# A change to a kernel

A Trainium2 kernel in Tile. Each change is traced through the code before it is run; then its result is given, and at the end why.

## The inputs

From the reference program:

~~~python
D_MODEL = 1024
BATCH = 1
SEQ = 1024
DEPTH = 1
DEC_BATCH = 8
DEC_SEQ = 8
PAST_LEN = 2048
PAGE_SIZE = 128
GLA_HEADS = 4
GLA_DV = D_MODEL // 2 // GLA_HEADS
GLA_DK = GLA_DV // 2
GLA_RANK = 16
GLA_NORMALIZER = 16.0
GLA_CHUNK = 16
NSA_HEADS = 8
NSA_DH = (D_MODEL - GLA_HEADS * GLA_DV) // NSA_HEADS
NSA_KVH = 2
NSA_G = NSA_HEADS // NSA_KVH
CMP_STRIDE = 16
CMP_LEN = 2 * CMP_STRIDE
CMP_HIDDEN = 4 * NSA_DH
SLC_BLOCK = 64
SLC_TOPN = 16
SEL_FORCE = 1.0e4
WINDOW = 512
Q_BLOCK = 128
SLC_QBLOCK = 32
D_FF = 4 * D_MODEL
EPS = 1e-6
GLA_QK = GLA_HEADS * GLA_DK
GLA_V = GLA_HEADS * GLA_DV
NSA_Q = NSA_HEADS * NSA_DH
NSA_KV = 6 * NSA_KVH * NSA_DH
NSA_GATE = 3 * NSA_HEADS
IN_SIZES = (GLA_QK, GLA_QK, GLA_V, GLA_RANK, GLA_V, NSA_Q, NSA_KV, NSA_GATE)
D_IN = 2 * GLA_QK + 2 * GLA_V + GLA_RANK + NSA_Q + NSA_KV + NSA_GATE
kernel_name = 'hymba_gla_nsa_decoder_step'
~~~

The reference program's inputs, by name, type and shape:

~~~text
x_prompt: float32 [1, 1024, 1024]
x_sample: float32 [8, 8, 1024]
cache_kv: float32 [1, 160, 128, 4, 2, 64]
state_win: float32 [1, 8, 512, 2, 2, 64]
state_gla: float32 [1, 8, 4, 64, 128]
page_table: int32 [8, 16]
c_prompt: float32 [1, 1024]
c_sample: float32 [8, 1024]
norm_mix_pre: float32 [1, 1024]
norm_mix_post: float32 [1, 1024]
norm_ffn_pre: float32 [1, 1024]
norm_ffn_post: float32 [1, 1024]
w_ada: float32 [1, 1024, 6144]
b_ada: float32 [1, 6144]
w_in: float32 [1, 1024, 2856]
gla_w_gate: float32 [1, 16, 256]
gla_b_gate: float32 [1, 256]
gla_norm: float32 [1, 128]
cmp_pos: float32 [1, 2, 32, 64]
cmp_w1: float32 [1, 2, 32, 64, 256]
cmp_b1: float32 [1, 2, 256]
cmp_w2: float32 [1, 2, 256, 64]
cmp_b2: float32 [1, 2, 64]
w_out: float32 [1, 1024, 1024]
w_up: float32 [1, 1024, 4096]
w_down: float32 [1, 4096, 1024]
~~~

## The kernel

This version passes the check below. Parts that the changes do not touch are left out, as marked.

~~~python
from contextlib import ExitStack
from itertools import cycle, product
import numpy as np
import concourse.bass as bass
import concourse.tile as tile
from concourse import mybir
F32 = mybir.dt.float32
F32R = mybir.dt.float32r
I32 = mybir.dt.int32
AF = mybir.ActivationFunctionType
OP = mybir.AluOpType
AX = mybir.AxisListType
D = 1024
NP = 1024
NS = 64
NT = NP + NS
EPS = 1e-6
BIG = 1e30
SLOPES = [2.0 ** -(h + 1) for h in range(8)]
CHUNKS = [(0, 384, 384), (384, 384, 384), (768, 256, 320)]
TILES = [(128 * i, 128) for i in range(8)] + [(NP, NS)]
SW, SS = (8, 7, 5, 4), (8, 7, 5, 4)
H2 = [(0, 256), (256, 128), (384, 128), (512, 256), (768, 320)]
SAMPLE_WORK = 10 + 4 * 28
STEPS = (SAMPLE_WORK, 16)
PARTS = [(0, 256, 256), (256, 256, 256), (512, 256, 256), (768, 256, 320)]
def total(part):
    return 2 * sum(8 * t + 8 + 128 * min(t + 1, 5) + 128 * (t + 1) for t in (range(6) if part < 3 else (6, 7)))
def shape_constants():
    c = {}
    p = np.arange(128)
    c["ident"] = np.eye(128, dtype=np.float32)
    r = np.arange(-896, 128)
    d = p[:, None] - r[None, :]
    big = {}
    big["m_sel"] = np.where(d >= 0, -d, -BIG).astype(np.float32)
    d = p[:, None] - np.arange(128)[None, :] + 512
    big["m_old"] = np.where(d <= 512, -d, -BIG).astype(np.float32)
    r = np.arange(-56, 8)
    d = p[:, None] - 16 * r[None, :] - 31
    c["m_cmp"] = np.where(d >= 0, -d, -BIG).astype(np.float32)
    c["row_valid"] = (p >= 31).astype(np.float32)[:, None]
    c["nslope"] = np.tile(-np.array(SLOPES, np.float32)[None, :], (128, 1))
    qs = np.zeros((128, 4), np.float32)
    for j in range(4):
# ... lines 46 to 63 left out
def sample_constants():
# ... lines 65 to 67 left out
    sl = np.array(SLOPES, np.float32)[kvh * 4 + g]
    row = np.arange(128)
    lt = (t[None, :] == row[:, None]).astype(np.float32)
    lt[8] = 1
    c["l_t"] = lt
# ... lines 73 to 97 left out
    c["blk"] = np.tile(np.where(np.arange(34) < 32, 64.0 * np.arange(34) - 2048, 0)[None, :], (128, 1)).astype(np.float32)
# ... lines 99 to 105 left out
    c["tri33"] = np.tile((s[None, :] < s[:, None]).astype(np.float32).reshape(1, -1), (128, 1))
    forced = np.zeros((1, 34), np.float32)
    forced[0, [0, 31, 32]] = 1
    c["nforced"] = np.tile(1 - forced, (128, 1))
    c["fscore"] = np.tile(1e4 * forced, (128, 1))
    st = np.arange(127) * 16
    bs = np.arange(33) * 64
    ov = np.minimum(st[:, None] + 32, bs[None, :] + 64) - np.maximum(st[:, None], bs[None, :])
    mm = np.zeros((128, 34), np.float32)
    mm[:127, :33] = np.clip(ov, 0, None) / 32
    c["m_map"] = mm
    first = ("l_t", "r_cmp", "r_slc", "r_win", "r_new", "oh_tok", "zero", "s_slope", "s_nslope", "spare")
    c["spare"] = c["zero"]
    return {**{k: c[k] for k in first}, **{k: v for k, v in c.items() if k not in first}}
def constants():
    c, big = shape_constants()
    f, at = {}, {}
    for n, d in (("cst", c), ("cst2", sample_constants()), ("cst3", big)):
        f[n], at[n] = pack(d)
    return f, at
def pack(c):
    at, off = {}, 0
    for k, v in c.items():
        at[k] = (off, v.shape[1])
        off += v.shape[1]
    return np.ascontiguousarray(np.concatenate(list(c.values()), 1)), at
FCOLS = [0, 128, 256, 384] + [1040 + 128 * i for i in range(4)] + [1552 + 128 * i for i in range(4)] \
    + [2064, 2192, 2320, 2576]
def layouts(i):
    f = {}
    x = np.concatenate([i["x_prompt"][0], i["x_sample"].reshape(NS, D)], 0)
    f["xT"] = x.T.reshape(8, 128, NT).transpose(1, 0, 2)
    c = np.concatenate([i["c_prompt"], i["c_sample"]], 0)
    f["cT"] = c.T.reshape(8, 128, 9).transpose(1, 0, 2)
    f["w_ada"] = i["w_ada"][0].reshape(4, 2, 128, 12, 512).transpose(3, 0, 2, 1, 4)
    f["b_ada"] = i["b_ada"].reshape(48, 128).T
    w = i["w_in"][0].reshape(8, 128, 2856).transpose(1, 0, 2)
    f["w_f"] = np.stack([w[:, :, a:a + 128] for a in FCOLS])
    f["w_za"] = np.concatenate([w[:, :, 1024:1040], w[:, :, 2816:2856]], 2)
    f["w_v"] = w[:, :, 512:1024].reshape(128, 2, 4, 2, 256).transpose(3, 1, 0, 2, 4)
    wt = np.concatenate([w[:, :, 2448:2576], w[:, :, 2704:2832]], 2)
    f["w_t"] = wt.reshape(128, 2, 4, 256).transpose(1, 0, 2, 3)
    f["wg"] = np.concatenate([i["gla_w_gate"][0], i["gla_b_gate"]], 0)
    f["w_out"] = i["w_out"][0].reshape(8, 128, 8, 128).transpose(2, 1, 0, 3)
    f["w_up"] = i["w_up"][0].reshape(8, 128, 32, 128).transpose(2, 1, 0, 3)
    f["w_down"] = i["w_down"][0].reshape(8, 4, 128, 4, 256).transpose(0, 3, 2, 1, 4)
    f["cw1"] = i["cmp_w1"][0].reshape(2, 4, 4, 128, 256).transpose(0, 1, 3, 2, 4)
    f["cb1"] = i["cmp_b1"].reshape(1, 2, 256)
    w2 = i["cmp_w2"][0].reshape(2, 2, 128, 64).transpose(2, 0, 1, 3)
    f["cw2"] = np.concatenate([w2, w2], 3)
    norms = [i[n].reshape(8, 128).T for n in ("norm_mix_pre", "norm_mix_post", "norm_ffn_pre", "norm_ffn_post")]
    b2 = i["cmp_b2"][0]
    f["small"] = np.concatenate(
        norms + [i["gla_norm"].reshape(128, 1), np.concatenate([b2[0], b2[0]])[:, None],
                 np.broadcast_to(np.concatenate([b2[1], b2[1]])[None], (128, 128)),
                 i["cmp_pos"][0].reshape(2, 16, 128).transpose(2, 0, 1).reshape(128, 32)], 1)
# ... lines 162 to 173 left out
OUTS = {
# ... lines 175 to 177 left out
def assemble(o):
    y = o["yT"].transpose(2, 1, 0).reshape(NT, D)
    rows = np.concatenate([o["okT"].transpose(2, 0, 1), o["ov"][:, None]], 1).reshape(NT, 4, 2, 64)
    win = np.stack([o["kwT"].T, o["vw"]], 1).reshape(NT, 2, 2, 64)
    ws = np.stack([o["wsk"].transpose(0, 2, 1), o["wsv"]], 2).reshape(1, 8, 512, 2, 2, 64)
    gp = o["gp"].reshape(2, 64, 2, 128).transpose(2, 0, 1, 3).reshape(1, 1, 4, 64, 128)
    gs = o["gs"].reshape(2, 64, 8, 2, 128).transpose(2, 3, 0, 1, 4).reshape(1, 8, 4, 64, 128)
    out = (y[None, :NP], y[NP:].reshape(8, 8, D), rows[None, None, :NP], rows[NP:].reshape(1, 8, 8, 4, 2, 64),
           win[None, None, NP - 512:NP], ws, gp, gs)
    return tuple(np.ascontiguousarray(v) for v in out)
class Prog:
    def __init__(self, nc, tc, a, at, dbg=None):
        self.nc, self.tc, self.a, self.at, self.dbg = nc, tc, a, at, dbg
        self.n = 0
        self.pages = {}
        self.slots = cycle(["wr", "wh", "wl", "wr", "wh", "wl", "wr"])
    def t(self, pool, shape, dt=F32, tag=None, bufs=None):
        self.n += 1
        kw = {} if bufs is None else {"bufs": bufs}
        return pool.tile(list(shape), dt, name=f"{tag}_{self.n}", tag=tag, **kw)
    def bank(self, tag):
        return self.t(self.ps, [128, 512], F32, tag, {"mm": 2, "dn": 2, "g": 3, "av": 1}[tag])
    def page_load(self, out, src, i, eng=None):
        eng = eng or self.nc.sync
        q = self.pages.setdefault(eng.engine, [])
        with ExitStack() as st:
            if len(q) >= 8:
                st.enter_context(self.tc.issue_after(q[-8].ins))
            v = eng.value_load(self.pt[0:1, i:i + 1], min_val=0, max_val=159)
        q.append(eng.dma_start(out, src[bass.ds(v, 1)].rearrange("o p n -> p (o n)")))
    def dump(self, name, ap):
        if self.dbg is not None and name in self.dbg:
            self.nc.sync.dma_start(self.dbg[name], ap)
    def split(self, h, l, src, lo=None):
        self.nc.scalar.copy(h, src)
        (lo or self.nc.vector).tensor_tensor(l, src, h.bitcast(F32), op=OP.subtract)
    def mm3(self, out, lhs, rhs, start, stop):
        (ah, al), (bh, bl) = lhs, rhs
        mm = self.nc.tensor.matmul
        mm(out, ah, bh, start=start, stop=False)
        mm(out, ah, bl, start=False, stop=False)
        mm(out, al, bh, start=False, stop=stop)
    def wunit(self, src, n, m, lo=None):
        r, h, l = (self.t(self.wp, [128, 1024], dt, tag, bufs)[:, :n * m].rearrange("p (n m) -> p n m", n=n)
                   for dt, tag, bufs in ((F32, "wr", 3), (F32R, "wh", 2), (F32R, "wl", 2)))
        self.nc.sync.dma_start(r, src)
        self.split(h, l, r, lo)
        return h, l
    def raw_unit(self):
        tag = next(self.slots)
        dt, bufs = (F32, 3) if tag == "wr" else (F32R, 2)
        x = self.t(self.wp, [128, 1024], dt, tag, bufs)
        return x if dt is F32 else x.bitcast(F32)
    def feat_linear(self, src, m, xs):
        h, l = self.wunit(src, 8, m)
        for x in xs:
            n = x[0].shape[2]
            ps = self.bank("mm")[:m, :n]
            for k in range(8):
                self.mm3(ps, (h[:, k, :], l[:, k, :]), (x[0][:, k], x[1][:, k]), k == 0, k == 7)
            yield ps
    def tok_linear(self, src, xs):
        units = [self.wunit(src[u], 4, 256) for u in range(2)]
        for c0, w in TILES:
            x, o = next((x, c0 - b) for x, (b, _, n) in zip(xs, CHUNKS) if b <= c0 < b + n)
            ps = self.bank("mm")[:w, :256]
            for k in range(8):
                h, l = units[k // 4]
                self.mm3(ps, (x[0][:, k, o:o + w], x[1][:, k, o:o + w]), (h[:, k % 4, :], l[:, k % 4, :]),
                         k == 0, k == 7)
            yield ps
    def run(self):
        nc, tc, a = self.nc, self.tc, self.a
        with ExitStack() as st:
            en = st.enter_context
            self.ps = en(tc.tile_pool(name="ps", bufs=1, space=bass.MemoryType.PSUM))
            cp = self.cp = en(tc.tile_pool(name="cp", bufs=1))
            self.wp = en(tc.tile_pool(name="wp", bufs=1))
            self.tags = {}
            self.pt = self.t(cp, [1, 128], I32, "pt")
            nc.sync.dma_start(self.pt, a["pt"])
            self.cst = self.t(cp, a["cst"].shape, F32, "cst")
            self.small = self.t(cp, a["small"].shape, F32, "small")
            self.mhalf = self.t(cp, [128, 16], F32, "mhalf")
            nc.gpsimd.memset(self.mhalf, -0.5)
            self.ada = self.t(cp, [128, 6, 8, 10], F32, "ada")
            self.cmp_stack = ExitStack()
            cw = self.pool(self.cmp_stack, "cw", side="right")
            self.cw2h = self.t(cw, [128, 2, 2, 128], F32R, "cw2h")
            self.cw2l = self.t(cw, [128, 2, 2, 128], F32R, "cw2l")
            self.brow = self.t(cw, [3, 2, 256], F32, "brow")
            dr = en(tc.tile_pool(name="dr", bufs=1, space=bass.MemoryType.DRAM))
            self.kcs = self.t(dr, [8, 128, 128], F32, "kcs")
            self.vcs = self.t(dr, [8, 128, 128], F32, "vcs")
            self.x2d = self.t(dr, [128, 8, NT], F32, "x2d")
            self.h2d = {c0: [self.t(dr, [128, 8, w], F32R, f"h2d{c0}_{i}") for i in range(2)] for c0, w in H2}
            self.qns = self.t(cp, [128, 4, 64], F32, "qns")
            self.kn = [self.t(cp, [128, 64], F32, f"kn{b}") for b in range(2)]
            self.vn = [self.t(cp, [64, 128], F32, f"vn{b}") for b in range(2)]
            self.gates = self.t(cp, [128, 8, 24], F32, "gates")
            self.gates_s = self.t(cp, [64, 24], F32, "gates_s")
            self.qd = self.t(dr, [128, 4, NP], F32, "qd")
            self.kvd = self.t(dr, [4, 128, NT], F32, "kvd")
            self.cgd = self.t(dr, [128, 4, NT], F32, "cgd")
            self.vd = self.t(dr, [2, 8, 128, 128], F32, "vd")
            self.right, self.xs, self.stats = ExitStack(), [], []
            self.first_phase()
            self.main_phase()
    def C(self, name):
        o, n = self.at["cst"][name]
        return self.cst[:, o:o + n]
    def first_phase(self):
        nc, tc, a = self.nc, self.tc, self.a
        with ExitStack() as st:
# ... lines 292 to 297 left out
            def load_w1(kind):
                for u in range(4):
                    r = self.t(self.wp, [128, 1024], F32, "wr", 3).rearrange("p (n m) -> p n m", n=4)
                    nc.sync.dma_start(r, a["cw1"][kind, u])
                    self.split(w1h[:, kind, 4 * u:4 * u + 4], w1l[:, kind, 4 * u:4 * u + 4], r)
            def load_pages(b):
                raw = self.t(raws[1 - b % 2], [128, 16, 256], F32, "raw", 1)
                for g in range(16):
                    self.page_load(raw[:, g, :], a["cc"], b * 16 + g, nc.gpsimd if g % 2 else nc.sync)
                return raw
            load_w1(0)
            raw0 = load_pages(0)
            nc.sync.dma_start(self.small, a["small"])
            nc.sync.dma_start(self.cst, a["cst"])
            nc.sync.dma_start(self.brow[2:3], a["cb1"])
            load_w1(1)
            w2 = self.t(self.wp, [128, 1024], F32, "wr", 3)[:, :512].rearrange("p (a b c) -> p a b c", a=2, b=2)
            nc.sync.dma_start(w2, a["cw2"])
            self.split(self.cw2h, self.cw2l, w2)
            po = t([128, 2, 16, 2], "po", F32R)
            pos = self.small[:, 162:194].rearrange("p (k t) -> p k t", k=2)
            self.split(po[:, :, :, 0], po[:, :, :, 1], pos)
            bcol = t([128, 4, 2], "bcol")
            def hidden_bias(kind):
                ps = self.bank("dn")[:2, :256]
                for k in range(16):
                    nc.tensor.matmul(ps, po[:, kind, k, :], w1h[:, kind, k, :], start=k == 0, stop=False)
                    nc.tensor.matmul(ps, po[:, kind, k, :], w1l[:, kind, k, :], start=False, stop=k == 15)
                nc.vector.tensor_copy(self.brow[0:2, kind, :], ps)
                psb = self.bank("dn")[:, :4].rearrange("p (a b) -> p a b", a=2)
                for fh in range(2):
                    nc.tensor.matmul(psb[:, fh], self.brow[:, kind, fh * 128:(fh + 1) * 128],
                                     self.C("ones")[:3, :2], start=True, stop=True)
                nc.vector.tensor_copy(bcol[:, 2 * kind:2 * kind + 2], psb)
            cT = t([128, 8, 9], "cT")
            nc.sync.dma_start(cT, a["cT"])
            cs = t([128, 8, 32], "cs")
            nc.vector.memset(cs, 0.0)
            nc.scalar.activation(cs[:, :, :9], cT, AF.Silu)
            bada = t([128, 48], "bada")
            nc.sync.dma_start(bada, a["b_ada"])
            def ada_chunk(ch):
                ps = self.bank("dn")
                ws = []
                for u in range(4):
                    w = self.raw_unit().rearrange("p (k n) -> p k n", k=2)
                    nc.sync.dma_start(w, a["w_ada"][ch, u])
                    ws += [w[:, 0], w[:, 1]]
                for k in (6, 7, 4, 5, 2, 3, 0, 1):
                    j = slice(32 * (k % 4), 32 * (k % 4) + 32)
                    nc.tensor.matmul(ps[j], cs[:, k, :], ws[k], start=k >= 4, stop=k < 4)
                row = t([128, 512], "arow", bufs=2)
                nc.vector.tensor_copy(row, ps)
                pe = self.bank("dn").rearrange("p (k j n) -> p k n j", k=4, j=4)
                for k in range(4):
                    nc.tensor.transpose(pe[:, k].rearrange("p n j -> p j n"), row[:, 128 * k:128 * k + 128], self.C("ident"))
                kind, k0 = divmod(ch, 2)
                dst = self.ada[:, kind, 4 * k0:4 * k0 + 4, :9]
                s = t([128, 4, 9], "asum", bufs=2)
                nc.vector.tensor_reduce(s, pe[:, :, :9], axis=AX.X, op=OP.add)
                bias = bada[:, 4 * ch:4 * ch + 4, None].to_broadcast([128, 4, 9])
                g = {1: 0, 2: 8, 4: 16, 5: 24}.get(kind)
                if g is None:
                    nc.vector.tensor_tensor(dst, s, bias, op=OP.add)
                else:
                    gain = self.small[:, g + 4 * k0:g + 4 * k0 + 4, None].to_broadcast([128, 4, 9])
                    nc.vector.tensor_tensor(s, s, bias, op=OP.add)
                    nc.vector.scalar_tensor_tensor(dst, s, 1.0 if kind in (1, 4) else 0.0, gain,
                                                   op0=OP.add, op1=OP.mult)
            def compress(b):
                raw = load_pages(b) if b else raw0
                for kind in range(2):
                    if b == 0:
                        hidden_bias(kind)
                    xh = t([128, 16, 130], "xh", F32R, 2)
                    xl = t([128, 16, 130], "xl", F32R, 2)
                    nc.vector.memset(xh[:, :, 128:130].bitcast(F32), 0.0)
                    nc.vector.memset(xl[:, :, 128:130].bitcast(F32), 0.0)
                    src = raw[:, :, kind * 128:(kind + 1) * 128].rearrange("p g (j c) -> p j g c", c=8)
                    self.split(xh[:, :, :128].rearrange("p j (g c) -> p j g c", c=8),
                               xl[:, :, :128].rearrange("p j (g c) -> p j g c", c=8), src)
                    hh = t([128, 2, 256], "hh", F32R, 1)
                    hl = t([128, 2, 256], "hl", F32R, 1)
                    for fh in range(2):
                        ps = self.bank("mm")[:, :256]
                        i = 0
                        for s in range(2):
                            for jp in range(8):
                                k = s * 8 + jp
                                f = slice(fh * 128, (fh + 1) * 128)
                                self.mm3(ps, (w1h[:, kind, k, f], w1l[:, kind, k, f]),
                                         (xh[:, 2 * jp:2 * jp + 2, s:s + 128], xl[:, 2 * jp:2 * jp + 2, s:s + 128]),
                                         k == 0, k == 15)
                        hid = t([128, 256], "hid", bufs=2)
                        nc.scalar.activation(hid, ps, AF.Silu, bias=bcol[:, kind * 2 + fh, 0:1])
                        nc.vector.tensor_copy(hh[:, fh], hid)
                        nc.vector.tensor_tensor(hl[:, fh], hid, hh[:, fh].bitcast(F32), op=OP.subtract)
                    if kind == 0:
                        ps = self.bank("g")[:, :256]
                        for fh in range(2):
                            self.mm3(ps, (self.cw2h[:, 0, fh], self.cw2l[:, 0, fh]), (hh[:, fh], hl[:, fh]),
                                     fh == 0, fh == 1)
                        kc = t([128, 128], "kc", bufs=2)
                        for h in range(2):
                            nc.vector.tensor_scalar(kc[h * 64:(h + 1) * 64], ps[h * 64:(h + 1) * 64, h * 128:(h + 1) * 128],
                                                    self.small[h * 64:(h + 1) * 64, 33:34], None, op0=OP.add)
                        nc.gpsimd.dma_start(self.kcs[b], kc)
                    else:
                        ps = self.bank("g")
                        for h in range(2):
                            for fh in range(2):
                                self.mm3(ps[:, h * 64:(h + 1) * 64],
                                         (hh[:, fh, h * 128:(h + 1) * 128], hl[:, fh, h * 128:(h + 1) * 128]),
                                         (self.cw2h[:, 1, fh, :64], self.cw2l[:, 1, fh, :64]), fh == 0, fh == 1)
                        vc = t([128, 128], "vc", bufs=2)
                        nc.vector.tensor_tensor(vc, ps[:, :128], self.small[:, 34:162], op=OP.add)
                        nc.gpsimd.dma_start(self.vcs[b], vc)
            for b in range(8):
                if 4 <= b < 7:
                    with ExitStack() as st2:
                        self.stats.append(self.pre_stats(self.pool(st2, "pre", side="right"), b - 4))
                if b == 7:
                    top.close()
                    self.hidden(0)
                    with ExitStack() as st2:
                        self.pre_norm(self.pool(st2, "pre", side="right"), 0, self.stats[0], 3)
                compress(b)
                for ch in range(2 * b, min(12, 2 * b + 2)):
                    ada_chunk(ch)
    def hidden(self, i):
        c0, npr, n = CHUNKS[i]
        hp = self.pool(self.right, f"hT{c0}", side="right")
        self.xs.append(tuple(self.t(hp, [128, 8, n], F32R, f"hT{k}") for k in range(2)))
    def sum_squares(self, pool, acc, pieces, bufs=2, tag="sq", eng=None):
        for k, p in enumerate(pieces):
            if k == 0:
                self.nc.scalar.activation(acc, p, AF.Square)
            else:
                sq = self.t(pool, [128, acc.shape[1]], F32, tag, bufs)
                self.nc.scalar.activation(sq, p, AF.Square)
                (eng or self.nc.vector).tensor_tensor(acc, acc, sq, op=OP.add)
    def rstd(self, pool, accs, n, count, tag="g"):
        r = self.t(pool, [128, len(accs) * -(-n // 128)], F32, "rs_r", 2)
        self.rstd_rows(pool, r, accs, n, count, tag)
        return self.rstd_spread(r, len(accs), n, tag)
    def rstd_rows(self, pool, r, accs, n, count, tag):
        nc = self.nc
        tiles = [(c, min(128, n - c)) for c in range(0, n, 128)]
        m = len(accs) * len(tiles)
        ss = self.bank(tag)[:, :2 * m].rearrange("p (m b) -> p m b", b=2)
# ... lines 448 to 453 left out
        full = n // 128
        for w, sel in ((128, slice(0, full)), (64, slice(full, None))):
            if w * (full < len(tiles) if w == 64 else full) == 0:
                continue
            v = lambda y: y.rearrange("p (i j) -> p i j", i=len(accs))[:w, :, sel]
            nc.vector.tensor_scalar(v(ms), v(ss[:, :, 0]), 1.0 / count, EPS, op0=OP.mult, op1=OP.add)
        nc.gpsimd.tensor_tensor(r, ms, self.mhalf[:, :m], op=OP.pow)
    def rstd_spread(self, r, k, n, tag):
        tiles = [(c, min(128, n - c)) for c in range(0, n, 128)]
        ps = self.bank(tag)[:, :k * n]
        for i in range(k):
            for j, (c, w) in enumerate(tiles):
                x = i * len(tiles) + j
                self.nc.tensor.matmul(ps[:, n * i + c:n * i + c + w], r[:w, x:x + 1].to_broadcast([w, 128]),
                                      self.C("ident")[:w, :w], start=True, stop=True)
        return ps
    def scaled(self, out, x, r, k, npr, n, mul):
        nc, ada = self.nc, self.ada
        nc.vector.scalar_tensor_tensor(out[:, :npr], x[:, :npr], ada[:, mul, k, 0:1], r[:, :npr], op0=OP.mult, op1=OP.mult)
        if n > npr:
            nc.vector.tensor_tensor(out[:, npr:n], x[:, npr:n], r[:, npr:n], op=OP.mult)
            self.per_sequence(out, out, k, npr, n, mul, OP.mult)
    def per_sequence(self, out, x, k, npr, n, i, op):
        v = lambda y: y[:, npr:n].rearrange("p (b t) -> p b t", t=8)
        self.nc.vector.tensor_tensor(v(out), v(x), self.ada[:, i, k, 1:9, None].to_broadcast([128, 8, 8]), op=op)
    def normed(self, h, l, u, x, r, k, npr, n, mul, add):
        nc = self.nc
        self.scaled(u, x, r, k, npr, n, mul)
        b = self.ada[:, add, k, 0:1]
        nc.scalar.activation(h[:, :npr], u[:, :npr], AF.Identity, bias=b)
        nc.vector.scalar_tensor_tensor(l[:, :npr], u[:, :npr], b, h[:, :npr].bitcast(F32), op0=OP.add, op1=OP.subtract)
        if n > npr:
            self.per_sequence(u, u, k, npr, n, add, OP.add)
            self.split(h[:, npr:n], l[:, npr:n], u[:, npr:n])
    def pool(self, st, name, **kw):
        return st.enter_context(self.tc.tile_pool(name=name, bufs=1, reuse_waits="tile", **kw))
    def main_phase(self):
        nc, tc, a = self.nc, self.tc, self.a
        ffn = ExitStack()
        with ExitStack() as top:
# ... lines 494 to 525 left out
            scores_pool, att = self.attention(kvs)
            between, work, done = self.sample(), 0, 0
            wouts, wouts2 = ExitStack(), ExitStack()
            catns = {}
# ... lines 530 to 563 left out
    def ffn_inputs(self, pool, ci):
        c0, _, n = CHUNKS[ci]
        return self.t(pool, [128, 8, n], F32R, "fh"), self.t(pool, [128, 8, n], F32R, "fl")
    def ffn_loads(self, x, ci):
        c0, _, n = CHUNKS[ci]
        for o, w in H2:
            if c0 <= o < c0 + n:
                for y, d in zip(x, self.h2d[o]):
                    self.nc.sync.dma_start(y[:, :, o - c0:o - c0 + w].bitcast(F32), d.bitcast(F32))
    def load_x(self, pool, i, k, bufs):
        c0, npr, n = CHUNKS[i]
        xt = self.t(pool, [128, 384], F32, "xt", bufs)[:, :n]
        self.nc.sync.dma_start(xt, self.a["xT"][:, k, c0:c0 + n])
        return xt
    def pre_stats(self, pool, i):
        n = CHUNKS[i][2]
        acc = self.t(pool, [128, 384], F32, "acc", 1)[:, :n]
        self.sum_squares(pool, acc, (self.load_x(pool, i, k, 3) for k in range(8)))
        out = self.t(self.cp, [128, 3], F32, f"r{i}")
        self.rstd_rows(pool, out, [acc], n, D, "av")
        return out
    def pre_norm(self, pool, i, r, bufs):
        npr, n = CHUNKS[i][1:]
        r = self.rstd_spread(r, 1, n, "av")
        for k in range(8):
            xt = self.load_x(pool, i, k, bufs)
            u = self.t(pool, [128, 384], F32, "sq", 2)[:, :n]
            self.normed(self.xs[i][0][:, k], self.xs[i][1][:, k], u, xt, r, k, npr, n, 1, 0)
    def project_gla(self, pool, xs):
# ... lines 593 to 595 left out
        for cis in (slice(0, 1), slice(1, 3)):
            F = lambda i: zip(self.feat_linear(a["w_f"][i], 128, xs[cis]), CHUNKS[cis])
# ... lines 598 to 603 left out
                    nc.tensor.transpose(pg[:w, (c0 + o) // 128], gt[:, o:o + w], self.C("ident")[:24, :24])
# ... lines 605 to 617 left out
    def project_gate(self, pool, xs):
        nc, a = self.nc, self.a
        for cis, i in product((slice(1, 3), slice(0, 1)), range(4)):
            for ps, (c0, npr, n) in zip(self.feat_linear(a["w_f"][4 + i], 128, xs[cis]), CHUNKS[cis]):
                e = self.t(pool, [128, 384], F32, "st", 2)[:, :n]
                nc.scalar.activation(e, ps, AF.Tanh, scale=0.5)
                nc.vector.scalar_tensor_tensor(e, e, 1.0, ps, op0=OP.add, op1=OP.mult)
                cat = self.catg[:, i, c0:c0 + n]
                nc.vector.scalar_tensor_tensor(cat, e, 0.5, cat, op0=OP.mult, op1=OP.mult)
                nc.gpsimd.dma_start(self.cgd[:, i, c0:c0 + n], cat)
    def project_q(self, pool, xs):
        nc, a = self.nc, self.a
        for i in range(4):
            for ps, (c0, npr, n) in zip(self.feat_linear(a["w_f"][8 + i], 128, xs), CHUNKS):
                s = self.t(pool, [128, 384], F32, "st", 2)[:, :n]
                nc.scalar.mul(s, ps, self.C("qscale")[:, i:i + 1])
                nc.gpsimd.dma_start(self.qd[:, i, c0:c0 + npr], s[:, :npr])
                if n > npr:
                    nc.vector.tensor_copy(self.qns[:, i], s[:, npr:])
    def project_kv(self, pool, xs):
        nc, a = self.nc, self.a
        F = lambda i: zip(self.feat_linear(a["w_f"][i], 128, xs), CHUNKS)
        stage = lambda n: self.t(pool, [128, 384], F32, "st", 2)[:, :n]
        for kind in range(4):
# ... lines 642 to 651 left out
        for (c0, w), ps in zip(TILES, self.tok_linear(a["w_t"], xs)):
# ... lines 653 to 679 left out
    def gla(self, st):
# ... lines 681 to 691 left out
        for i in range(8):
# ... lines 693 to 701 left out
            B = t([128, 2, 138], "B")
# ... lines 703 to 711 left out
            E = t([128, 2, 9, 8], "E")
# ... lines 713 to 716 left out
            BE = t([128, 2, 9], "BE", 2)
# ... lines 718 to 732 left out
            for p in range(2):
                KI = t([128, 8, 8, 16], "KI", 2)
# ... lines 735 to 765 left out
                nc.tensor.transpose(pt[:, c], o[:, c], self.C("ident"))
# ... lines 767 to 769 left out
                nc.tensor.transpose(pk[:, p], ko[:, p].rearrange("p a b -> p (a b)"), self.C("ident"))
# ... lines 771 to 784 left out
    def gla_sample(self, pool):
# ... lines 786 to 808 left out
        QB = t([128, 2, 2, 64], "QB8")
# ... lines 810 to 817 left out
        A = t([64, 4, 64], "A8")
# ... lines 819 to 839 left out
            nc.tensor.transpose(pk[:, p], eo[:, p], self.C("ident"))
        KT = t([128, 2, 128], "kt8", 1, F32R)
# ... lines 842 to 861 left out
    def keys_values(self, st):
# ... lines 863 to 868 left out
        with ExitStack() as st2:
# ... lines 870 to 872 left out
            M = 2 * nb
# ... lines 874 to 897 left out
                    nc.tensor.transpose(pt[:, f], e[:, f * 128:(f + 1) * 128], self.C("ident")[:M, :M])
# ... lines 899 to 939 left out
    def gate(self, S, r, e):
        if e == 2:
            self.nc.scalar.mul(S, S, r)
        else:
            (self.nc.vector if e else self.nc.gpsimd).tensor_scalar(S, S, r, 0.0, op0=OP.mult, op1=OP.add)
    def attention(self, st):
# ... lines 946 to 951 left out
        def scores_pool(p):
            nonlocal sp
            sp = p
        m_sel, m_old, m_cmp = big[:, :1024], big[:, 1024:], self.C("m_cmp")
        def tile_attention(tt, c0):
            q32 = t([128, 4, 128], "q32", 2)
            nc.sync.dma_start(q32, self.qd[:, :, 128 * tt:128 * tt + 128])
            QS = t([128, 4, 2, 128], "QS", 2, F32R)
# ... lines 960 to 973 left out
            for kvh in range(2):
                av = self.bank("av")
                first = True
                for br, vb, k0, pieces in branches:
                    K = self.KC[:, kvh] if vb is None else self.KK[vb][:, kvh, :, k0:]
# ... lines 979 to 982 left out
                    S = [self.t(sp, [128, shape], F32, tag, bufs)[:, :width] for _ in range(4)]
# ... lines 984 to 1008 left out
                    for c in range(0, width, 128):
                        cw = min(128, width - c)
                        V = self.VC[:cw, kvh] if vb is None else self.VV[:, (k0 + c) // 128, vb, kvh]
                        pt = self.bank("g")[:cw]
                        for g in range(4):
                            nc.tensor.transpose(pt[:, 128 * g:128 * g + 128], S[g][:, c:c + cw], self.C("ident"))
# ... lines 1015 to 1027 left out
    def sample_select(self, keep, pool):
        nc = self.nc
        t = lambda shape, tag, bufs=1, dt=F32: self.t(pool, shape, dt, tag, bufs)
        C = self.C2
# ... lines 1032 to 1054 left out
        PC = self.PC = self.t(keep, [128, 4, 128], F32, "PC")
# ... lines 1056 to 1064 left out
            nc.tensor.transpose(pt[:, 128 * pr:128 * pr + 128], PC[:, pr], self.C("ident"))
# ... lines 1066 to 1093 left out
    def load_tables(self, keep, t):
        nc, a = self.nc, self.a
        n = self.at["cst2"]["spare"][0] + 1
        self.cst2 = t(list(a["cst2"].shape), "cst2")
        nc.sync.dma_start(self.cst2, a["cst2"])
        self.cstr = self.t(keep, [128, n], F32R, "cstr")
        nc.vector.tensor_copy(self.cstr[:, :n - 4], self.cst2[:, :n - 4])
        self.cols = self.t(keep, [128, 4], F32, "cols")
        nc.vector.tensor_copy(self.cols, self.cst2[:, n - 4:n])
    def R2(self, name):
        o, n = self.at["cst2"][name]
        return self.cstr[:, o:o + n]
    def C2(self, name):
        o, n = self.at["cst2"][name]
        i = o - self.at["cst2"]["zero"][0]
        return self.cols[:, i:i + 1] if 0 <= i < 4 else self.cst2[:, o:o + n]
    def scores(self, ps, pr, keys, lt, rt):
        mm = self.nc.tensor.matmul
        mm(ps, lt, rt, start=True, stop=False)
        for b2 in range(2):
            mm(ps, self.Q[:, pr, b2], keys(b2), start=False, stop=b2 == 1)
    def softmax(self, S, mx, sm):
        nc = self.nc
        nc.vector.tensor_tensor(mx, mx, self.C2("s_nslope"), op=OP.mult)
        nc.scalar.activation(S, S, AF.Exp, scale=self.C2("s_slope"), bias=mx, accum_out=sm)
        nc.vector.tensor_scalar(sm, sm, 1e-30, None, op0=OP.max)
        nc.vector.reciprocal(sm, sm)
    def add_max(self, out, ps, tab, prev, mx):
        self.nc.vector.tensor_tensor_reduce(out=out, in0=ps, in1=tab, op0=OP.add, op1=OP.max, scale=1.0,
                                            scalar=-3e38 if prev is None else prev, accum_out=mx)
    def sample_attention(self, pool):
        nc, a, C = self.nc, self.a, self.C2
        t = lambda shape, tag, bufs=1, dt=F32: self.t(pool, shape, dt, tag, bufs)
        slots = cycle(["", "su", "", "", "", "su", "", "", ""])
        def unit():
            return t([128, 1024], "su", 2) if next(slots) else self.raw_unit()
        def load_pages(pr, q):
            us = []
            for b2 in range(2):
                u = unit().rearrange("p (g n) -> p g n", g=4)
                for g in range(4):
                    self.page_load(u[:, g], a["ckv"], (2 * pr + b2) * 16 + 4 * q + g, nc.gpsimd if g % 2 else nc.sync)
                us.append(u)
            return us
        def weigh(out, P, items, first, last):
            k = len(items)
            w = P.shape[1] // k
            pt = self.bank("mm")[:w, :128 * k]
            for g in range(k):
                nc.tensor.transpose(pt[:, 128 * g:128 * g + 128], P[:, w * g:w * g + w], self.C("ident"))
            PT = t([128, 512], "PT", 2)[:w, :128 * k]
            nc.scalar.copy(PT, pt)
            for g, v in enumerate(items):
                for o, x in v:
                    n = int(np.prod(x.shape[1:]))
                    nc.tensor.matmul(out[:, o:o + n], PT[:, 128 * g:128 * g + 128], x,
                                     start=first and g == 0, stop=last and g == k - 1 and x is v[-1][1])
        lt = self.R2("l_t")[:9]
        zero = C("zero")
        pair = lambda x: [(0, x[:, None, :].to_broadcast([64, 2, 128]))]
        for pr in range(4):
            mx, sm = t([128, 3], "mxs", 2), t([128, 2], "sms", 2)
# ... lines 1156 to 1164 left out
            W = t([128, 576], "Ws", 1)
            ps = self.bank("mm")
            self.scores(ps, pr, lambda b2: wk[:, b2], lt, self.R2("r_win")[:9])
            self.add_max(W[:, :512], ps, zero.to_broadcast([128, 512]), None, mx[:, 0:1])
            ps = self.bank("mm")[:, :64]
            self.scores(ps, pr, lambda b2: self.kn[1], *new)
            self.add_max(W[:, 512:], ps, zero.to_broadcast([128, 64]), mx[:, 0:1], mx[:, 2:3])
            yield 4
            self.softmax(W, mx[:, 2:3], sm[:, 1:2])
            nc.vector.tensor_tensor(sm[:, 1:2], sm[:, 1:2], self.G[:, pr, 2:3], op=OP.mult)
            nc.vector.tensor_scalar(W, W, sm[:, 1:2], None, op0=OP.mult)
            po = self.bank("mm").rearrange("p (a n) -> p a n", a=2)
            weigh(po[:, 1], self.PC[:, pr], [[(0, vc.rearrange("p b c -> p (b c)"))]], True, False)
            yield 1
            weigh(po[:, 1], W[:, :512], [[(0, wv[:, :, g])] for g in range(4)], False, False)
            weigh(po[:, 1], W[:, 512:], [pair(self.vn[1])], False, True)
            yield 2
            S = t([128, 2112], "Ss", 1)
            pen = self.pen[:, pr]
            for q in range(4):
                ps = self.bank("mm")
                self.scores(ps, pr, lambda b2: pages[q][b2][:, :, :128], lt,
                            self.R2("r_slc")[:9, None, :].to_broadcast([9, 8, 64]))
                self.add_max(S[:, 512 * q:512 * q + 512].rearrange("p (b i) -> p b i", i=64),
                             ps.rearrange("p (b i) -> p b i", i=64),
                             pen[:, 8 * q:8 * q + 8, None].to_broadcast([128, 8, 64]),
                             mx[:, 0:1] if q else None, mx[:, 0:1])
                yield 2
            ps = self.bank("mm")[:, :64]
            self.scores(ps, pr, lambda b2: self.kn[0], *new)
            self.add_max(S[:, 2048:], ps, pen[:, 32:33].to_broadcast([128, 64]), mx[:, 0:1], mx[:, 1:2])
            self.softmax(S, mx[:, 1:2], sm[:, 0:1])
            nc.vector.tensor_tensor(sm[:, 0:1], sm[:, 0:1], self.G[:, pr, 1:2], op=OP.mult)
            yield 3
            weigh(po[:, 0], S[:, 2048:], [pair(self.vn[0])], True, False)
            for q in range(4):
                items = [[(128 * b2, pages[q][b2][:, g, 128:]) for b2 in range(2)] for g in range(4)]
                weigh(po[:, 0], S[:, 512 * q:512 * q + 512], items, False, q == 3)
                yield 2
            O = t([128, 64], "O", 1)
            for b2 in range(2):
                for h in range(2):
                    s = slice(64 * b2 + 32 * h, 64 * b2 + 32 * h + 32)
                    c = slice(128 * b2 + 64 * h, 128 * b2 + 64 * h + 64)
                    nc.vector.tensor_scalar(O[s], po[s, 0, c], sm[s, 0:1], None, op0=OP.mult)
                    nc.vector.tensor_tensor(O[s], O[s], po[s, 1, c], op=OP.add)
            pt = self.bank("mm")[:64, :128]
            nc.tensor.transpose(pt, O, self.C("ident"))
            for par in range(2):
                for b2 in range(2):
                    src = pt.rearrange("p (b h g r t) -> p b r (h g) t", b=2, h=2, g=2, r=2)[:, b2, par]
                    c = (2 * pr + b2) * 8
                    nc.scalar.copy(self.cats[64 * par:64 * par + 64, :, c:c + 8], src)
            yield 1
    def sample(self):
        keep_stack = ExitStack()
        keep = self.pool(keep_stack, "keep", side="right")
        with ExitStack() as st:
            yield from self.sample_select(keep, self.pool(st, "sel", side="right"))
        with ExitStack() as st:
            yield from self.sample_attention(self.pool(st, "sat", side="right"))
        keep_stack.close()
    def wout_inputs(self, pool, catn, tok0, npr, n):
        t = lambda shape, tag, bufs=1, dt=F32: self.t(pool, shape, dt, tag, bufs)
        bufs = 2 if tok0 < 512 else 1
        x = t([128, 8, n], "cth", bufs, F32R), t([128, 8, n], "ctl", bufs, F32R)
        for k in range(8):
            if k < 4:
                cg = t([128, n], "xt", 2)
                self.nc.sync.dma_start(cg, self.cgd[:, k, tok0:tok0 + n])
                self.split(x[0][:, k], x[1][:, k], cg)
            else:
                self.split(x[0][:, k, :npr], x[1][:, k, :npr], catn[:, k - 4])
                if n > npr:
                    self.split(x[0][:, k, npr:], x[1][:, k, npr:], self.cats[:, k - 4])
        return x
    def wout(self, xs, x2s):
        for d in range(8):
            for ps, x2 in zip(self.feat_linear(self.a["w_out"][d], 128, xs), x2s):
                self.nc.scalar.copy(x2[:, d], ps)
                yield 1
    def wout_norms(self, pool, bank, x2, tok0, npr, n):
        nc, a = self.nc, self.a
# ... lines 1248 to 1251 left out
        for d in range(8):
# ... lines 1253 to 1256 left out
            nc.vector.tensor_tensor(x2[:, d], u, xt, op=OP.add)
        nc.gpsimd.dma_start(self.x2d[:, :, tok0:tok0 + n], x2)
        self.sum_squares(pool, acc, (x2[:, d] for d in range(8)), 2, "u")
        r = self.rstd(pool, [acc], n, D, bank)
# ... lines 1261 to 1264 left out
        for c0, w in H2:
            o = c0 - tok0
            if 0 <= o < n:
                for i in range(2):
                    nc.gpsimd.dma_start(self.h2d[c0][i].bitcast(F32), x[i][:, :, o:o + w].bitcast(F32))
    def ffn(self, st, x):
        nc, a = self.nc, self.a
# ... lines 1272 to 1278 left out
        t = lambda shape, tag, bufs=1, dt=F32: self.t(pool, shape, dt, tag, bufs)
        def up(ch, cis):
            out = {ci: [] for ci in cis}
            for f in range(4):
                w = self.wunit(a["w_up"][4 * ch + f], 8, 128, nc.gpsimd if cis == (0,) and f % 2 else None)
                for ci in cis:
                    n = CHUNKS[ci][2]
                    ps = self.bank("mm")[:, :n]
                    for k in range(8):
                        self.mm3(ps, (w[0][:, k], w[1][:, k]), (x[ci][0][:, k], x[ci][1][:, k]), k == 0, k == 7)
# ... lines 1289 to 1294 left out
            return out
        def down(ch, d2, hids):
            w = self.wunit(a["w_down"][ch, d2], 4, 256, nc.gpsimd if 0 in hids and len(hids) == 1 and ch < 2 and d2 % 2 else None)
            for dd in range(2):
                d = 2 * d2 + dd
                m = slice(128 * dd, 128 * dd + 128)
                for ci, hl in hids.items():
                    c0, npr, n = CHUNKS[ci]
                    ps = self.bank("dn")[:, :n]
                    for f in range(4):
                        self.mm3(ps, (w[0][:, f, m], w[1][:, f, m]), hl[f], f == 0, f == 3)
                    o = fo[ci][:, d]
                    if ch == 0:
                        nc.scalar.copy(o, ps)
                    else:
                        nc.vector.tensor_tensor(o, o, ps, op=OP.add)
        def out_norm(fo, c0, npr, n):
            acc = t([128, 384], "acc", 1)[:, :n]
            xts = []
            for d in range(8):
                xts.append(t([128, 384], "xt", 8)[:, :n])
                nc.sync.dma_start(xts[d], self.x2d[:, d, c0:c0 + n])
            self.sum_squares(pool, acc, (fo[:, d] for d in range(8)), 2, "sq", nc.gpsimd if c0 < 768 else None)
            for d in range(8):
                nc.scalar.mul(fo[:, d, :npr], fo[:, d, :npr], self.ada[:, 5, d, 0:1])
                if n > npr:
                    self.per_sequence(fo[:, d], fo[:, d], d, npr, n, 5, OP.mult)
            r = self.rstd(pool, [acc], n, D)
            for d in range(8):
                u = us(n)
                nc.vector.tensor_tensor(u, fo[:, d], r, op=OP.mult)
                (nc.gpsimd if d % 2 == 0 else nc.vector).tensor_tensor(xts[d], u, xts[d], op=OP.add)
                (nc.scalar if d % 2 else nc.sync).dma_start(a["yT"][:, d, c0:c0 + n], xts[d])
        for ch, cis in ((0, (0,)), (1, (0,)), (0, (1,)), (0, (2,)), (1, (1,2))):
            hids = up(ch, cis)
            for d2 in range(4):
                down(ch, d2, hids)
        for ch in range(2, 7):
# ... lines 1333 to 1340 left out
INS = ["cst", "small", "pt", "xT", "cT", "w_ada", "b_ada", "w_f", "w_za", "w_v", "w_t", "wg", "w_out", "w_up",
       "w_down", "cw1", "cb1", "cw2", "cc", "ckv", "swk", "swv", "sg", "cst2", "cst3"]
def kernel(**inputs):
# ... lines 1344 to 1350 left out
    for n in INS:
        a[n] = nc.dram_tensor(n, arrays[n].shape, mybir.dt.from_np(arrays[n].dtype), kind="ExternalInput").ap()
    for n, shape in OUTS.items():
        a[n] = nc.dram_tensor(n, shape, F32, kind="ExternalOutput").ap()
# ... lines 1355 to 1358 left out
TC = {"schedule_with_timeline_sim": True}
~~~

## The check

Each version is built for the chip and then run in the instruction-level simulator with its race detector on. The run must end, and the outputs must be finite and agree with the reference within bounds. A version can fail by a data race, a semaphore race, a deadlock, NaN or inf, wrong values, a read of memory that it has not written, or a refusal by the build. The simulator fills memory that was never written with NaN and refuses most reads of bytes that still belong to an earlier tile. Tile gives a tile its slot at its first write; tiles of one tag take their slots in the order in which the code first writes them, while other ready work may be reordered; a deadlock over slots is found when the kernel is built.

## Change 1, to the kernel above

~~~diff
--- before.py
+++ after.py
@@ -1,5 +1,5 @@
 from contextlib import ExitStack
-from itertools import cycle, product
+from itertools import cycle, islice, product
 import numpy as np
 import concourse.bass as bass
 import concourse.tile as tile
@@ -21,7 +21,7 @@
 TILES = [(128 * i, 128) for i in range(8)] + [(NP, NS)]
 SW, SS = (8, 7, 5, 4), (8, 7, 5, 4)
 H2 = [(0, 256), (256, 128), (384, 128), (512, 256), (768, 320)]
-SAMPLE_WORK = 10 + 4 * 28
+SAMPLE_WORK = 10 + 4 * 28 + 8 * 3
 STEPS = (SAMPLE_WORK, 16)
 PARTS = [(0, 256, 256), (256, 256, 256), (512, 256, 256), (768, 256, 320)]
 def total(part):
@@ -137,7 +137,7 @@
     f["xT"] = x.T.reshape(8, 128, NT).transpose(1, 0, 2)
     c = np.concatenate([i["c_prompt"], i["c_sample"]], 0)
     f["cT"] = c.T.reshape(8, 128, 9).transpose(1, 0, 2)
-    f["w_ada"] = i["w_ada"][0].reshape(4, 2, 128, 12, 512).transpose(3, 0, 2, 1, 4)
+    f["w_ada"] = i["w_ada"][0].reshape(2, 4, 128, 12, 2, 256).transpose(3, 4, 0, 2, 1, 5).reshape(12, 4, 128, 4, 256)
     f["b_ada"] = i["b_ada"].reshape(48, 128).T
     w = i["w_in"][0].reshape(8, 128, 2856).transpose(1, 0, 2)
     f["w_f"] = np.stack([w[:, :, a:a + 128] for a in FCOLS])
@@ -261,6 +261,8 @@
             self.mhalf = self.t(cp, [128, 16], F32, "mhalf")
             nc.gpsimd.memset(self.mhalf, -0.5)
             self.ada = self.t(cp, [128, 6, 8, 10], F32, "ada")
+            self.cs = self.t(cp, [128, 8, 9], F32, "cs")
+            self.bada = self.t(cp, [128, 48], F32, "bada")
             self.cmp_stack = ExitStack()
             cw = self.pool(self.cmp_stack, "cw", side="right")
             self.cw2h = self.t(cw, [128, 2, 2, 128], F32R, "cw2h")
@@ -331,39 +333,8 @@
                 nc.vector.tensor_copy(bcol[:, 2 * kind:2 * kind + 2], psb)
             cT = t([128, 8, 9], "cT")
             nc.sync.dma_start(cT, a["cT"])
-            cs = t([128, 8, 32], "cs")
-            nc.vector.memset(cs, 0.0)
-            nc.scalar.activation(cs[:, :, :9], cT, AF.Silu)
-            bada = t([128, 48], "bada")
-            nc.sync.dma_start(bada, a["b_ada"])
-            def ada_chunk(ch):
-                ps = self.bank("dn")
-                ws = []
-                for u in range(4):
-                    w = self.raw_unit().rearrange("p (k n) -> p k n", k=2)
-                    nc.sync.dma_start(w, a["w_ada"][ch, u])
-                    ws += [w[:, 0], w[:, 1]]
-                for k in (6, 7, 4, 5, 2, 3, 0, 1):
-                    j = slice(32 * (k % 4), 32 * (k % 4) + 32)
-                    nc.tensor.matmul(ps[j], cs[:, k, :], ws[k], start=k >= 4, stop=k < 4)
-                row = t([128, 512], "arow", bufs=2)
-                nc.vector.tensor_copy(row, ps)
-                pe = self.bank("dn").rearrange("p (k j n) -> p k n j", k=4, j=4)
-                for k in range(4):
-                    nc.tensor.transpose(pe[:, k].rearrange("p n j -> p j n"), row[:, 128 * k:128 * k + 128], self.C("ident"))
-                kind, k0 = divmod(ch, 2)
-                dst = self.ada[:, kind, 4 * k0:4 * k0 + 4, :9]
-                s = t([128, 4, 9], "asum", bufs=2)
-                nc.vector.tensor_reduce(s, pe[:, :, :9], axis=AX.X, op=OP.add)
-                bias = bada[:, 4 * ch:4 * ch + 4, None].to_broadcast([128, 4, 9])
-                g = {1: 0, 2: 8, 4: 16, 5: 24}.get(kind)
-                if g is None:
-                    nc.vector.tensor_tensor(dst, s, bias, op=OP.add)
-                else:
-                    gain = self.small[:, g + 4 * k0:g + 4 * k0 + 4, None].to_broadcast([128, 4, 9])
-                    nc.vector.tensor_tensor(s, s, bias, op=OP.add)
-                    nc.vector.scalar_tensor_tensor(dst, s, 1.0 if kind in (1, 4) else 0.0, gain,
-                                                   op0=OP.add, op1=OP.mult)
+            nc.scalar.activation(self.cs, cT, AF.Silu)
+            nc.sync.dma_start(self.bada, a["b_ada"])
             def compress(b):
                 raw = load_pages(b) if b else raw0
                 for kind in range(2):
@@ -422,8 +393,38 @@
                     with ExitStack() as st2:
                         self.pre_norm(self.pool(st2, "pre", side="right"), 0, self.stats[0], 3)
                 compress(b)
-                for ch in range(2 * b, min(12, 2 * b + 2)):
-                    ada_chunk(ch)
+                for ch in range(2 * b, min(4, 2 * b + 2)):
+                    self.ada_chunk(ch, "dn")
+    def ada_chunk(self, ch, tag):
+        nc, a = self.nc, self.a
+        x = self.raw_unit()
+        row, s = x[:, :512], x[:, 512:548].rearrange("p (k n) -> p k n", k=4)
+        cs = x[:, 576:832].rearrange("p (k n) -> p k n", k=8)
+        nc.gpsimd.memset(cs, 0.0)
+        nc.gpsimd.tensor_copy(cs[:, :, :9], self.cs)
+        ps = self.bank(tag)
+        for u in range(4):
+            w = self.raw_unit().rearrange("p (k n) -> p k n", k=4)
+            nc.sync.dma_start(w, a["w_ada"][ch, u])
+            f, kh = divmod(u, 2)
+            for k in range(4):
+                nc.tensor.matmul(ps[32 * k:32 * k + 32, 256 * f:256 * f + 256], cs[:, 4 * kh + k, :], w[:, k],
+                                 start=kh == 0, stop=kh == 1)
+        nc.vector.tensor_copy(row, ps)
+        pe = self.bank(tag).rearrange("p (k j n) -> p k n j", k=4, j=4)
+        for k in range(4):
+            nc.tensor.transpose(pe[:, k].rearrange("p n j -> p j n"), row[:, 128 * k:128 * k + 128], self.C("ident"))
+        kind, k0 = divmod(ch, 2)
+        dst = self.ada[:, kind, 4 * k0:4 * k0 + 4, :9]
+        nc.vector.tensor_reduce(s, pe[:, :, :9], axis=AX.X, op=OP.add)
+        bias = self.bada[:, 4 * ch:4 * ch + 4, None].to_broadcast([128, 4, 9])
+        g = {1: 0, 2: 8, 4: 16, 5: 24}.get(kind)
+        if g is None:
+            nc.vector.tensor_tensor(dst, s, bias, op=OP.add)
+        else:
+            gain = self.small[:, g + 4 * k0:g + 4 * k0 + 4, None].to_broadcast([128, 4, 9])
+            nc.vector.tensor_tensor(s, s, bias, op=OP.add)
+            nc.vector.scalar_tensor_tensor(dst, s, 1.0 if kind in (1, 4) else 0.0, gain, op0=OP.add, op1=OP.mult)
     def hidden(self, i):
         c0, npr, n = CHUNKS[i]
         hp = self.pool(self.right, f"hT{c0}", side="right")
@@ -1217,6 +1218,19 @@
                     nc.scalar.copy(self.cats[64 * par:64 * par + 64, :, c:c + 8], src)
             yield 1
     def sample(self):
+        chunks, done = iter(range(4, 12)), 0
+        for step in self.sample_steps():
+            done += step
+            yield step
+            if done >= 12:
+                done = 0
+                for ch in islice(chunks, 1):
+                    self.ada_chunk(ch, "g")
+                    yield 3
+        for ch in chunks:
+            self.ada_chunk(ch, "g")
+            yield 3
+    def sample_steps(self):
         keep_stack = ExitStack()
         keep = self.pool(keep_stack, "keep", side="right")
         with ExitStack() as st:
~~~

### Trace

1. The hunks, in order:
- Import: adds `islice`.
- `SAMPLE_WORK`: grows by 8*3 = 24, to 146.
- Layout: `w_ada` becomes [12, 4, 128, 4, 256].
- `run`: adds `self.cs` [128, 8, 9] and `self.bada` [128, 48] in `cp`.
- `first_phase`: drops the local `cs`, `bada`, `arow`, `asum` and the closure. `AF.Silu` now writes `self.cs`.
- First-phase loop: runs only chunks 0 to 3, tag "dn".
- Method `ada_chunk`: row, sums and padded `cs` live in one `raw_unit` (tags wr, wh, wl); two banks of `tag`.
- `sample`: wraps `sample_steps` and inserts chunks 4 to 11 on bank tag "g".

2. Layout. Rows of 1024 split as (kh 2, k 4, p 128) and columns of 6144 as (12, f 2, 256). `transpose(3, 4, 0, 2, 1, 5)` gives (ch, f, kh, p, k, n), so u = 2f + kh, and `f, kh = divmod(u, 2)` decodes it. Feature block 4*kh + k matches `cs[:, 4 * kh + k, :]`. For u = 0: f 0, kh 0, blocks 0 to 3. For u = 3: f 1, kh 1, blocks 4 to 7, columns 256 to 511. The load is [128, 4, 256], which fills the 1024-column unit. The values agree.

3. Padded activations. `nc.gpsimd.memset(cs, 0.0)` writes columns 576 to 831 (8 * 32 = 256), then `tensor_copy(cs[:, :, :9], self.cs)` fills nine of each 32. `row` is 0 to 511 and `s` is 512 to 547 (4 * 9 = 36), so nothing overlaps. Every read part is written first: cs by the two GpSimd instructions, row by `tensor_copy(row, ps)`, s by the reduce. All are SBUF operands, which GpSimd may touch; GpSimd does not touch `ps`.

4. Accumulation. Could a start flag destroy a half-finished group? The Trainium skill's PSUM page says a first matmul clears the written-bits, not the data, of the bank in the quadrants written. For quadrant k: u=0 starts columns 0 to 255, u=1 adds and finishes them. Then u=2 starts columns 256 to 511, clearing bits of finished columns whose data stays, and u=3 adds. In code order the sums are right.

5. Could the scheduler put u=2 before u=1, since their weights sit in different slots? That would make u=1 overwrite. Two TensorE accesses to one bank of one tensor keep queue order under the bank tracker, and that ordering keeps u=1 ahead of u=2. All four matmuls of a unit use all 128 rows, so no two row tiles meet in one bank.

6. Fold and bias. `ps` holds in partitions 32k + n the partial sum over kh. The four transposes put column block k into `pe[:, k]` as (j, n), and the reduce over X adds the four j. `pe[:, :, :9]` reads n 0 to 8 only, all written. Chunk 4 gives kind 2, k0 0; chunk 11 gives kind 5, k0 1. The gain offsets are unchanged.

7. Who reads `ada` before it is written? `pre_norm` passes mul 1, add 0: kinds 0 and 1, which are chunks 0 to 3, done after `compress(0)` and `compress(1)`. The first `pre_norm` is at b == 7. Kind 5 is read in `out_norm`. The `wout_norms` body is partly left out, but it follows `wout`, and the printed flow has `between` start as `self.sample()` with `STEPS = (SAMPLE_WORK, 16)`. Its place in `main_phase` is not printed.

8. Pace. The printed yields of one pr are 4, 1, 2, 4*2, 3, 4*2, 1 = 27, against the constant's 28. Select accounts for 9, against the constant's 10. Counting `done`:
- pr 0: 9, then 13 after the yield of 4: chunk 4. Then 1, 3, 5, 7, 9, 11, 14 after the yield of 3: chunk 5. The rest is 8 + 1 = 9.
- pr 1: 9, then 13: chunk 6; again 14: chunk 7; remainder 9.
- pr 3: chunks 10 and 11, remainder 9, no more insertion.

The tail loop is empty. The total is 117 + 24 = 141, against the constant's 146. The end of `sample_steps` closes `keep` on the same final request as before.

9. Slots inside one chunk. The cycle is wr, wh, wl, wr, wh, wl, wr. Any five consecutive requests hold at most 3 wr, 2 wh and 2 wl: starting at index 3 they are wr, wh, wl, wr, wr. So x can stay live while all four weights load, and a chunk cannot block itself. First phase: 4 * 5 = 20 units.

10. Slots in the sample. A pr asks for eight page units and two more: by the nine-entry cycle, pr 0 takes eight raw units and two su. So all seven wp slots can be held by pages when chunk 4 comes in code. Its memset must wait for a page tile whose last readers (`weigh(po[:, 0], ...)`) come later in code. Is this a cycle? The remaining work of the pr uses banks "mm", tiles PT, S, O, and no further raw unit in the printed lines. The chunk's banks are "g", so nothing in "mm" stands behind it. Other ready work may pass the waiting memset. Pages release, x and weights get slots, then the next pr's pages follow. No cycle appears.

11. Through attention: its `pt = self.bank("g")` tiles after a chunk wait for that chunk's two g tiles, and those wait for pages. A cycle needs the sample's later "mm" tiles to wait for attention. If attention's scores used "mm", a score waiting for an S tile could hold one bank while the transposes stand behind the chunk. That bank tag is in left-out lines of `tile_attention`; printed ones show only "av" and "g". Not decidable, and carried as the main risk. g has three banks: a chunk needs two in turn, with one left for a live attention tile.

12. `wout` takes wp units and "mm" too, but the paced order puts it after the sample, as the page slots already require. `wunit` then finds slots after the chunks drain.

13. Space. `cp` grows by 288 + 192 = 480 bytes per partition, while the first-phase pool loses about 5.6 KB. Main-phase totals cannot be formed; growth is small.

14. Removed waits: the old memset of cs preceded `AF.Silu` on the same tile; now `self.cs` is written whole by the activation, and Tile orders the copy behind it. `bada` is loaded before any bias read, tracked by tile. `self.cs` and `self.bada` stay in `cp`, so main-phase reads find them alive.

15. Weighing. No certain fault was found. The riskiest new access is x's memset in a wp slot held by pages; it closes on `ps = self.bank("mm")` and `pt = self.bank("mm")[...]` in the sample against `self.ada_chunk(ch, "g")`, leaving the unseen score bank and unseen space as the remainder. The forecast is a pass.

Verdict before the run: it passes the check (chance of passing: 77 in 100).

### Result

The version passed the check. It also gave the right result on a Trainium2 chip.

## Why change 1 passed

A near version deadlocked:

~~~text
DeadlockException: Deadlock detected!
Tile wh_1011_8678 (needed by I-8679, InstDMACopy from kernel.py::408) is waiting for a slot of tag 'wh' of pool 'wp' (bufs=2); all of that tag's slots are held by wh_965_8259, wh_969_8423.
Tile wl_1012_8684 (needed by I-8685, InstDMACopy from kernel.py::408) is waiting for a slot of tag 'wl' of pool 'wp' (bufs=2); all of that tag's slots are held by wl_966_8300, wl_970_8464.
Tile vc_1167_9297 (needed by I-9298, InstDMACopy from kernel.py::1159) is waiting for a slot of tag 'vc' of pool 'sat' (bufs=1); all of that tag's slots are held by vc_961_8212.
[cut]
~~~

From that version to this one:

~~~diff
--- before.py
+++ after.py
@@ -138,5 +138,5 @@
     c = np.concatenate([i["c_prompt"], i["c_sample"]], 0)
     f["cT"] = c.T.reshape(8, 128, 9).transpose(1, 0, 2)
-    f["w_ada"] = i["w_ada"][0].reshape(2, 4, 128, 12, 2, 256).transpose(3, 0, 4, 2, 1, 5).reshape(12, 4, 128, 4, 256)
+    f["w_ada"] = i["w_ada"][0].reshape(2, 4, 128, 12, 2, 256).transpose(3, 4, 0, 2, 1, 5).reshape(12, 4, 128, 4, 256)
     f["b_ada"] = i["b_ada"].reshape(48, 128).T
     w = i["w_in"][0].reshape(8, 128, 2856).transpose(1, 0, 2)
@@ -407,5 +407,5 @@
             w = self.raw_unit().rearrange("p (k n) -> p k n", k=4)
             nc.sync.dma_start(w, a["w_ada"][ch, u])
-            kh, f = divmod(u, 2)
+            f, kh = divmod(u, 2)
             for k in range(4):
                 nc.tensor.matmul(ps[32 * k:32 * k + 32, 256 * f:256 * f + 256], cs[:, 4 * kh + k, :], w[:, k],
@@ -1226,8 +1226,8 @@
                 done = 0
                 for ch in islice(chunks, 1):
-                    self.ada_chunk(ch, "mm")
+                    self.ada_chunk(ch, "g")
                     yield 3
         for ch in chunks:
-            self.ada_chunk(ch, "mm")
+            self.ada_chunk(ch, "g")
             yield 3
     def sample_steps(self):
~~~

The easiest place to break is an ada chunk run mid-pair while `pages` still hold `wp` slots. After `yield 4`, `ada_chunk` asks for five raw units, some on slots whose pages are last read by `weigh(po[:, 0], ...)`, later in code. What keeps this right is `self.ada_chunk(ch, "g")`: `ps` and `pe` lie outside tag "mm", so `po`, the `pt` tiles and the later score banks do not stand behind them.

The near version passed "mm". Tiles of one tag are first written in code order. `pe` comes before `po`; its transposes read `row`, the copy of `ps` made after all four weights. The weights wait for page slots, the pages for `weigh` and `scores`, and those for "mm" tiles behind `pe`: a cycle.

The message fits. Counting `t` calls with 20 first-phase units and eight in the first pair gives a chunk with `x` 1009, `ps` 1010 and weights from 1011; `wh_1011` and `wl_1012` are its first and second, loaded by the w_ada `dma_start`. The likely page tiles are the holders `wh_965`, `wh_969`, `wl_966` and `wl_970`. `vc_1167` waits because `vc_961` is read by `weigh(po[:, 1], self.PC[:, pr], ...)`, which has not run. The order rule comes from the checker's text; the holders come from the message.

The trace in hindsight. The forecast was right. Step 10 decided it: chunk banks on "g", the sample's remaining work on "mm", page slots released later. Step 4 also holds: with `f, kh = divmod(u, 2)` each half finishes, in code order, before the next start clears the written-bits. Recounted: the printed yields of a pair sum to 27, 20 first-phase units, a constant of 122 + 24 = 146, 5600 bytes freed.

Step 5 holds too: Tile does not order two TensorE accesses to one bank of one tensor, such as these matmuls into `ps`, beyond queue order, and that order keeps u=1 ahead of u=2. The emitted order was safe, as the right values show. Steps 10 and 12 rested partly on unseen page and `main_phase` lines; step 11 left attention's score tag open. The pass settles that no slot cycle goes through attention and that the space suffices.

To carry over. When work that needs slots still held by open tiles is inserted into a generator, check that its PSUM tag is not one the holders' remaining readers must still claim, since first writes within a tag follow code order.
